# Forward pass of transformer layers with recurrent, windowed and sparse attention mixers

A Trainium2 kernel in Tile, and a series of changes to it. Each change is traced through the code, then its result is given.

The kernel runs a small stack of mixer and feed-forward layers over 512, later 256, tokens on one core. Most weight blocks arrive by `nc.sync` DMA in tiles of tag `raw`; `wchunk` rounds them to an F32R part `hi` and keeps the remainder in `lo`, and each product with such a pair is three matmuls accumulated in PSUM (`mmW`, `mmX`). PSUM is eight one-slot tags, `b0` to `b7`, handed out in turn by the `ring` helpers; SBUF tiles share slots by pool and tag. The framework derives waits from the tiles that instructions read and write, and gives a slot to the next tile of its tag only after every access to the old one has ended. Modulation vectors `adaT` are computed in chunks by `ada_chunk`, placed between the recurrence and attention steps.

## The inputs

The reference program's inputs, by name, type and shape:

~~~text
x: float32 [1, 256, 1024]
c: float32 [1, 1024]
ctx: float32 [1, 256, 1024]
c_ctx: float32 [1024]
w_ada: float32 [2, 1024, 6144]
b_ada: float32 [2, 6144]
g_pre_mix: float32 [2, 1024]
g_post_mix: float32 [2, 1024]
g_pre_ff: float32 [2, 1024]
g_post_ff: float32 [2, 1024]
w_in_even: float32 [1, 1024, 2688]
w_in_odd: float32 [1, 1024, 2304]
w_out: float32 [2, 1024, 1024]
w_ff1: float32 [2, 1024, 4096]
w_ff2: float32 [2, 4096, 1024]
a_mu_prev: float32 [1, 1920]
a_mu_next: float32 [1, 1920]
a_w0: float32 [1, 2, 512]
a_w2: float32 [1, 2, 64, 512]
a_a0: float32 [1, 2, 512]
a_a2: float32 [1, 2, 64, 512]
a_g2: float32 [1, 128, 512]
a_k_k: float32 [1, 512]
a_k_a: float32 [1, 512]
a_r_k: float32 [1, 8, 64]
a_gn_w: float32 [1, 512]
a_gn_b: float32 [1, 512]
b_sink: float32 [1, 8]
c_rpb: float32 [1, 8, 15, 31]
d_q_gain: float32 [1, 64]
d_k_gain: float32 [1, 64]
norm_mix_w_2: float32 [1, 1024]
w_in_2: float32 [1, 1024, 6424]
cmp_pe_k_2: float32 [1, 32, 64]
cmp_w1_k_2: float32 [1, 2048, 256]
cmp_w2_k_2: float32 [1, 256, 64]
cmp_pe_v_2: float32 [1, 32, 64]
cmp_w1_v_2: float32 [1, 2048, 256]
cmp_w2_v_2: float32 [1, 256, 64]
w_nsa_branch_2: float32 [1, 512, 1024]
ret_gn_w_2: float32 [1, 4, 256]
w_ret_branch_2: float32 [1, 1024, 1024]
w_mix_out_2: float32 [1, 1024, 1024]
norm_ffn_w_2: float32 [1, 1024]
w_ffn_up_2: float32 [1, 1024, 5632]
ffn_conv_w_2: float32 [1, 3, 5632]
ffn_conv_b_2: float32 [1, 5632]
w_ffn_down_2: float32 [1, 2816, 1024]
norm_final_w_2: float32 [1024]
~~~

## The kernel

This version passes the check below. Parts that the changes do not touch are left out, as marked.

~~~python
import math
from contextlib import ExitStack
import numpy as np
import concourse.bass as bass
import concourse.tile as tile
from concourse import mybir
from concourse._compat import with_exitstack
F32 = mybir.dt.float32
F32R = mybir.dt.float32r
AF = mybir.ActivationFunctionType
OP = mybir.AluOpType
AX = mybir.AxisListType
PSUM = bass.MemoryType.PSUM
NEG = -1e30
EPS = 1e-6
GN_EPS = 64e-5
CDEC = math.exp(-0.5)
def _const_tables():
    f = np.float32
    p = np.arange(128)
    out = {}
    out["ident"] = np.eye(128)
# ... lines 23 to 30 left out
    def perm(partner):
        a = np.zeros((128, 128))
        for m in range(128):
            if partner[m] >= 0:
                a[partner[m], m] = 1.0
        return a
# ... lines 37 to 73 left out
    out["bandB"] = np.where(a + 128 - b <= 128, 0.0, NEG)
    out["causal"] = np.where(b <= a, 0.0, NEG)
    qc, kc = (p % 64)[:, None], np.arange(64)[None, :]
    ws = np.clip(qc - 8, 0, 48)
    out["colm"] = np.where((kc >= ws) & (kc < ws + 16), 0.0, NEG)[::-1]
    out["flip"] = (p[:, None] // 64 == p[None, :] // 64) & (p[:, None] % 64 + p[None, :] % 64 == 63)
    c = np.arange(16)
    cm, c01 = [], []
    for i in range(2):
        ok = (c[None, :] * 16 + 31 <= (p[:, None] + 128 * i)) & (c[None, :] < 15)
        cm.append(np.where(ok, 0.0, NEG))
        c01.append(ok.astype(float))
    out["cmpm"] = np.concatenate(cm, 1)
    out["m16"] = (p[:, None] // 16 == np.arange(8)[None, :]).astype(float)
    out["cmp01"] = np.concatenate(c01, 1)
    lg = np.log1p(-np.exp2(-5.0 - np.arange(4)))
    i = np.arange(256)[None, None, :]
    jj = p[:, None, None]
    dk = np.where(i >= jj, np.exp(lg[None, :, None] * np.maximum(i - jj, 0)), 0.0)
    out["decay"] = dk.reshape(128, 1024)
    return {k: np.ascontiguousarray(v, dtype=f) for k, v in out.items()}
_TAB = _const_tables()
_CGRP = {
    "c0": ["ident", "ones2", "hsel", "hsel2", "p_ax", "ax_cos", "ax_sin", "bandA", "bandB"],
    "c1": ["gm_f", "gm_b", "lv_f", "lv_b", "sc_f", "sc_b", "i64"],
    "c2": ["colm", "flip"],
    "c3": ["p_nsa", "p_ret", "nsa_cos", "nsa_sin", "ret_cos", "ret_sin", "causal", "cmpm", "cmp01", "m16", "decay"],
}
_COFF, _CSIZE = {}, {}
# ... lines 103 to 108 left out
_PV = {}
_pvn = 0
for _n, _len in [
    ("b_ada", 2 * 6144), ("g_pre_mix", 2048), ("g_post_mix", 2048), ("g_pre_ff", 2048), ("g_post_ff", 2048),
    ("a_mu_prev", 1920), ("a_mu_next", 1920), ("a_w0", 1024), ("a_a0", 1024), ("a_k_k", 512), ("a_k_a", 512),
    ("a_r_k", 512), ("a_gn_w", 512), ("a_gn_b", 512), ("d_q_gain", 128), ("d_k_gain", 128),
    ("ret_gn_w_2", 1024),
    ("ffn_conv_w_2", 3 * 5632), ("ffn_conv_b_2", 5632), ("c", 1024), ("c_ctx", 1024),
# ... lines 117 to 120 left out
_NPV = _pvn
@with_exitstack
def body(ctx: ExitStack, tc: tile.TileContext, A, out, dbg=None):
    nc = tc.nc
    V, S, G, T = nc.vector, nc.scalar, nc.gpsimd, nc.tensor
    R = lambda ap: ap.bitcast(F32)
    cp = ctx.enter_context(tc.tile_pool(name="cp", bufs=1))
    sm = ctx.enter_context(tc.tile_pool(name="sm", bufs=4))
    psp = ctx.enter_context(tc.tile_pool(name="psp", bufs=1, space=PSUM))
    def ring(*banks):
        n = [0]
        def take(name):
            b = banks[n[0] % len(banks)]
            n[0] += 1
            return psp.tile([128, 512], F32, name=name, tag=f"b{b}")
        return take
    B_D = ring(0, 1)
    B_S, B_P, B_O = ring(2, 3, 4), ring(5, 6), ring(7)
    B_N, B_A = ring(6, 7), ring(7)
# ... lines 140 to 142 left out
    B_PREP, B_INV, B_REC = ring(0, 1, 2), (ring(3), ring(4), ring(5)), ring(6)
    cst = {}
    def load_const(g, pool):
        t_ = pool.tile([128, _CSIZE[g]], F32, name="cst_" + g)
# ... lines 147 to 150 left out
    pv = cp.tile([128, _NPV], F32, name="pv")
    G.dma_start(pv, A["pvec"])
    load_const("c0", cp)
    ident = cst["ident"]
    def vec(n, i=0, k=None):
        o, w = _PV[n]
        return pv[:, o + i:o + (w if k is None else i + k)]
    neghalf = cp.tile([128, 16], F32, name="neghalf")
    G.memset(neghalf, -0.5)
    def rsqrt(x, scale, eps, n, name):
        r = sm.tile([128, n], F32, name=name, tag=f"rs{n}")
        G.tensor_scalar(r, x, scale, eps, op0=OP.mult, op1=OP.add)
        y = sm.tile([128, n], F32, name=name + "y", tag=f"rsy{n}")
# ... lines 164 to 166 left out
    def wraw(W, r0, kt, c0, n, name="raw"):
        t_ = hl[0].tile([128, 1024], F32, name=name, tag="raw", bufs=hl[1])
        v_ = t_[:, :kt * n].rearrange("p (k c) -> p k c", k=kt)
        nc.sync.dma_start(v_, W[r0:r0 + kt * 128, c0:c0 + n].rearrange("(k p) c -> p k c", p=128))
        return t_, v_
    def wchunk(W, r0, kt, c0, n):
        raw, _ = wraw(W, r0, kt, c0, n)
        hi = hl[0].tile([128, 1024], F32R, name="whi", tag="whi")
        lo = hl[0].tile([128, 1024], F32R, name="wlo", tag="wlo")
        tot = kt * n
        S.activation(hi[:, :tot], raw[:, :tot], AF.Copy)
        V.tensor_tensor(lo[:, :tot], raw[:, :tot], R(hi[:, :tot]), op=OP.subtract)
        r3 = lambda t_: t_[:, :tot].rearrange("p (k c) -> p k c", k=kt)
        return r3(hi), r3(lo)
    def wrows(W, r0, kt, c0, n=512):
        o = []
        for q in range(0, kt, 2):
# ... lines 184 to 186 left out
        return o
    def mmW(p_, wh, wl, xh, xl, first, last):
        T.matmul(p_, wh, xh, start=first, stop=False)
        T.matmul(p_, wh, xl, start=False, stop=False)
        T.matmul(p_, wl, xh, start=False, stop=last)
    def mmX(p_, xh, xl, wh, wl, first, last):
        T.matmul(p_, xh, wh, start=first, stop=False)
        T.matmul(p_, xh, wl, start=False, stop=False)
        T.matmul(p_, xl, wh, start=False, stop=last)
    def gemm_T(W, cols, xh, xl, evac, halves=0, toks=(0, 512), kt=8):
        lo_t, hi_t = toks
        i = 0
# ... lines 199 to 222 left out
    def split(dst_h, dst_l, src):
        S.activation(dst_h, src, AF.Copy)
        V.tensor_tensor(dst_l, src, R(dst_h), op=OP.subtract)
    adaT = [cp.tile([128, 48, 2], F32, name=f"adaT{l}") for l in range(2)]
    sT = cp.tile([128, 8, 32], F32, name="sT")
    G.memset(sT, 0.0)
    for i, n in enumerate(("c", "c_ctx")):
        th = sm.tile([128, 8], F32, name="sth", tag="sth", bufs=1)
        S.activation(th, vec(n), AF.Tanh, scale=0.5)
        t2 = sm.tile([128, 8], F32, name="sth2", tag="sth2", bufs=1)
        V.scalar_tensor_tensor(t2, th, 1.0, vec(n), op0=OP.add, op1=OP.mult)
        V.tensor_scalar(sT[:, :, i], t2, 0.5, None, op0=OP.mult)
    def ada_chunk(l, j, pool=None, bank=None):
        p_ = (bank or B_A)("psA")
        for q in range(4):
            kq, c0 = q % 2, q // 2 * 256
            if pool is None:
                _, w = wraw(A["w_ada"][l], kq * 512, 4, j * 512 + c0, 256, name="wada")
            else:
                w = pool.tile([128, 1024], F32, name="wada", tag="wada", bufs=4).rearrange("p (k c) -> p k c", k=4)
                nc.sync.dma_start(w, A["w_ada"][l][kq * 512:kq * 512 + 512, j * 512 + c0:j * 512 + c0 + 256]
                            .rearrange("(k p) c -> p k c", p=128))
            for g in range(4):
                T.matmul(p_[32 * g:32 * g + 32, c0:c0 + 256], sT[:, 4 * kq + g, :], w[:, g, :], start=kq == 0,
                         stop=kq == 1)
        r = sm.tile([128, 512], F32, name="adar", tag="junk4", bufs=1)
        S.activation(r, p_, AF.Copy)
        q_ = (bank or B_A)("psA2")
        for b in range(4):
            T.transpose(q_[:, b * 128:(b + 1) * 128], r[:, b * 128:(b + 1) * 128], ident)
        a_ = sm.tile([128, 4, 2], F32, name="adas", tag="adas", bufs=2)
        V.tensor_reduce(a_, q_.rearrange("p (b g r) -> p b r g", b=4, g=4)[:, :, 0:2, :], axis=AX.X, op=OP.add)
        o, _w = _PV["b_ada"]
        o += l * 48 + j * 4
        V.tensor_tensor(adaT[l][:, 4 * j:4 * j + 4, :], a_, pv[:, o:o + 4][:, :, None].to_broadcast([128, 4, 2]),
                        op=OP.add)
    def gain_vec(gname, l, part, who, name, o=0, n=8):
        t_ = cp.tile([128, n], F32, name=name)
        V.scalar_tensor_tensor(t_, adaT[l][:, 8 * part + o:8 * part + o + n, who], 1.0, vec(gname, 8 * l + o, n),
                               op0=OP.add, op1=OP.mult)
        return t_
    def bcast_rows(pool, tvec, name, tag, scale=1.0):
        o = pool.tile([128, 1024], F32, name=name, tag=tag)
# ... lines 266 to 272 left out
    def gain_rows(pool, gname, l, part, who, name, tag):
        t_ = sm.tile([128, 8], F32, name="gt_" + name, tag="gt", bufs=2)
        V.scalar_tensor_tensor(t_, adaT[l][:, 8 * part:8 * part + 8, who], 1.0, vec(gname, 8 * l, 8), op0=OP.add,
                               op1=OP.mult)
        return bcast_rows(pool, t_, "gr_" + name, tag)
    def gate_rows(pool, l, part, gname, who, name, tag):
        t_ = sm.tile([128, 8], F32, name="gt_" + name, tag="gt", bufs=2)
        V.tensor_tensor(t_, adaT[l][:, 8 * part:8 * part + 8, who], vec(gname, 8 * l, 8), op=OP.mult)
        return bcast_rows(pool, t_, "gr_" + name, tag, 32.0)
    def shift_rows(l, part, who, name):
        t_ = sm.tile([128, 8], F32, name="st_" + name, tag="gt", bufs=2)
# ... lines 284 to 286 left out
        o = sm.tile([8, 128], F32, name="s8_" + name, tag=f"s8{who}", bufs=1)
        V.tensor_copy(o, p_[0:8, 0:128])
        return o
    def rstd_of(pieces, name):
        ss = sm.tile([128, 2], F32, name="ss" + name, tag="ss")
        for i, ap in enumerate(pieces):
            junk = sm.tile([128, 1024], mybir.dt.bfloat16, name="junk", tag="junk4", bufs=1)
            S.activation(junk[:, :512], ap, AF.Square, accum_out=ss[:, i:i + 1])
        q = sm.tile([128, 1], F32, name="q" + name, tag="rs1")
        G.tensor_scalar(q, ss[:, 0:1], ss[:, 1:2], 1024 * EPS, op0=OP.add, op1=OP.add)
        r = sm.tile([128, 1], F32, name="r" + name, tag="rsy1")
        G.tensor_tensor(r, q, neghalf[:, :1], op=OP.pow)
        return r
    HS = (slice(0, 512), slice(512, 1024))
    def diag_of(r, name):
        d = sm.tile([128, 128], F32, name="dg" + name, tag="dg", bufs=2)
        V.tensor_scalar(d, ident, r, 32.0, op0=OP.mult, op1=OP.mult)
        return d
    def norm_T(pool, h, grow, s8, uh, ul, name):
        r = rstd_of([h[:, x] for x in HS], name)
        gx = pool.tile([128, 1024], F32, name="gx" + name, tag="gx")
        for x in HS:
            V.tensor_tensor(gx[:, x], h[:, x], grow[:, x], op=OP.mult)
        d = diag_of(r, name)
        for half in range(2):
            p_ = B_N("psN")
            if s8 is not None:
                for j in range(4):
                    f = 4 * half + j
                    T.matmul(p_[:, j * 128:(j + 1) * 128], s8, ident[0:8, f:f + 1].to_broadcast([8, 128]),
                             start=j == 0, stop=False, skip_group_check=True)
            for j in range(4):
                f = 4 * half + j
                T.matmul(p_[:, j * 128:(j + 1) * 128], gx[:, f * 128:(f + 1) * 128], d, start=s8 is None, stop=True,
                         skip_group_check=True)
            fs = slice(4 * half, 4 * half + 4)
            split(uh[:, fs, :], ul[:, fs, :], p_.rearrange("p (f t) -> p f t", f=4))
    def post_norm_add(pool, h, o_parts, grow, name):
        r = rstd_of(o_parts, name)
        t_ = pool.tile([128, 1024], F32, name="pn" + name, tag="xn")
        for x, ap in zip(HS, o_parts):
            V.tensor_tensor(t_[:, x], ap, grow[:, x], op=OP.mult)
        for x in HS:
            V.scalar_tensor_tensor(h[:, x], t_[:, x], r, h[:, x], op0=OP.mult, op1=OP.add)
    opened = []
    def opool(name, bufs=1, side=None):
        cm = tc.tile_pool(name=name, bufs=bufs, side=side)
        opened.append(cm)
        return cm, cm.__enter__()
    def cpool(*cms):
        for cm in cms:
            opened.remove(cm)
            cm.__exit__(None, None, None)
    def close_all():
        cpool(*opened[::-1])
    LAT, CTX = 0, 1
# ... lines 343 to 348 left out
    def hsrc(i):
        src = A["ctx"] if i < 2 else A["x"]
        return src[0, (i % 2) * 128:(i % 2) * 128 + 128, :]
    tok = lambda i: slice(i * 128, (i + 1) * 128)
    xT = un.tile([128, 8, 512], F32, name="xT", tag="xT", bufs=1)
    for i in range(4):
        h_ = un.tile([128, 1024], F32, name=f"hin{i}", tag="hin", bufs=3)
# ... lines 356 to 368 left out
    uh = up.tile([128, 8, 512], F32R, name="uh", tag="uh")
    ul = up.tile([128, 8, 512], F32R, name="ul", tag="ul")
    def modulated(kh):
        gs = {w: gain_vec("g_pre_mix", 0, 1, w, f"gs0{w}{kh}", 4 * kh, 4) for w in (LAT, CTX)}
        for j in range(4):
            f = 4 * kh + j
            u_ = un.tile([128, 512], F32, name="u_", tag="u_")
# ... lines 376 to 385 left out
    c0m = cp.tile([128, 15], F32, name="c0m")
    V.tensor_tensor(c0m, vec("a_mu_prev"), vec("a_mu_next"), op=OP.add)
    V.tensor_scalar(c0m, c0m, -1.0, 1.0, op0=OP.mult, op1=OP.add)
    lora = mix.tile([128, 3, 512], F32, name="lora")
    rkv = {}
    def pT_of(j):
        if j >= 12:
            return lora[:, j - 12, :]
        if j not in rkv:
            rkv[j] = mix.tile([128, 512], F32, name=f"rkv{j}", tag="rkv"[j // 4] + "T", bufs=4)
# ... lines 396 to 409 left out
    def rope_T(pool, x, pname, cname, sname):
        p_ = B_P("psR")
        T.matmul(p_[:, :256], cst[pname], x, start=True, stop=True)
        b_ = pool.tile([128, 256], F32, name="ropeb", tag="ropeb", bufs=2)
        V.tensor_tensor(b_, p_[:, :256], cst[sname], op=OP.mult)
        V.tensor_tensor(x, x, cst[cname], op=OP.mult)
        V.tensor_tensor(x, x, b_, op=OP.add)
    def v_rows(dst, src, n):
        p_ = B_P("psV")
        for i in range(n):
            T.transpose(p_[:, i * 128:(i + 1) * 128], src[:, i * 128:(i + 1) * 128], ident)
        S.activation(dst, p_[:, :n * 128].rearrange("p (i f) -> p i f", i=n), AF.Copy)
    def swap_halves(dst, src):
        V.tensor_copy(dst[0:64], src[64:128])
        V.tensor_copy(dst[64:128], src[0:64])
    def evac_b(tag, p_):
# ... lines 426 to 433 left out
        else:
            v_ = sm.tile([128, 512], F32, name="vtmp", tag="junk4", bufs=1)
# ... lines 436 to 459 left out
    qB = attB.tile([128, 4, 512], F32, name="qB")
    kB = attB.tile([128, 2, 512], F32, name="kB")
    vBn = attB.tile([128, 4, 128], F32, name="vBn")
# ... lines 463 to 465 left out
    def attn4(pool, heads, qf, kf, vf, nk, dst_h, dst_l, sink=None, bias=None, rq=None, flip=None):
        nt = nk // 128
        o_ = B_O("psO")
        for pr in range(2):
            hs = heads[2 * pr:2 * pr + 2]
            pts, nm = [], sm.tile([128, 2], F32, name="nm", tag="nm")
            for x, hd in enumerate(hs):
                p_ = B_S("psS")
                pts.append(p_)
                for kap, o in kf(hd):
                    T.matmul(p_[:, o:o + kap.shape[-1]], qf(hd), kap, start=True, stop=flip is None)
                if flip is not None:
                    ap, o, n = flip(hd)
                    T.matmul(p_[:, o:o + n], cst["flip"], ap, start=False, stop=True)
                if bias is not None:
                    for ap, o, n in bias(hd):
                        V.tensor_tensor(p_[:, o:o + n], p_[:, o:o + n], ap, op=OP.add)
                V.tensor_reduce(nm[:, x:x + 1], p_[:, :nk], axis=AX.X, op=OP.max, negate=True)
            if rq is not None:
                V.tensor_tensor(nm, nm, rq(hs), op=OP.mult)
            if sink is not None:
                V.tensor_tensor(nm, nm, sink(hs), op=OP.min)
            sums = sm.tile([128, 2], F32, name="sums", tag="sums")
            P = pool.tile([128, 2, nk], F32, name="P", tag="P", bufs=2)
            for x, hd in enumerate(hs):
                sc = 1.0 if rq is None else rq(hs)[:, x:x + 1]
                S.activation(P[:, x, :], pts[x][:, :nk], AF.Exp, bias=nm[:, x:x + 1], scale=sc,
                             accum_out=sums[:, x:x + 1])
            if sink is not None:
                es = sm.tile([128, 2], F32, name="es", tag="es")
                V.tensor_tensor(es, nm, sink(hs), op=OP.subtract)
                S.activation(es, es, AF.Exp)
                V.tensor_tensor(sums, sums, es, op=OP.add)
            V.reciprocal(sums, sums)
            for x in range(2):
                V.tensor_scalar(P[:, x, :], P[:, x, :], sums[:, x:x + 1], None, op0=OP.mult)
            for x, hd in enumerate(hs):
                tr = B_P("psP")
                for j in range(nt):
                    T.transpose(tr[:, j * 128:(j + 1) * 128], P[:, x, j * 128:(j + 1) * 128], ident)
                PT = pool.tile([128, nk], F32, name="PT", tag="PT", bufs=4)
                if x % 2:
                    V.tensor_copy(PT, tr[:, :nk])
                else:
                    S.activation(PT, tr[:, :nk], AF.Copy)
                for j in range(nt):
                    T.matmul(o_[x * 64:x * 64 + 64, pr * 128:pr * 128 + 128], vf(hd, j), PT[:, j * 128:(j + 1) * 128],
                             start=j == 0, stop=j == nt - 1)
        ov = o_[:, :256].rearrange("p (a t) -> p a t", a=2)
        S.activation(dst_h, ov, AF.Copy)
        V.tensor_tensor(dst_l, ov, R(dst_h), op=OP.subtract)
    moB = [mob.tile([128, 4, 512], F32R, name=n) for n in ("moBh", "moBl")]
    nsink = cp.tile([128, 8], F32, name="nsink")
    G.dma_start(nsink, bass.AP(tensor=A["b_sink"].tensor, offset=A["b_sink"].offset, ap=[[0, 128], [1, 8]]))
    V.tensor_scalar(nsink, nsink, -1.0, None, op0=OP.mult)
    def b_attn():
# ... lines 522 to 527 left out
                    def kf(hd):
                        t_ = kB[64 * (hd % 2):64 * (hd % 2) + 64, 0 if hd % 2 == g else 1, :]
                        return [(t_[:, 0:256], 0)] if seq == 0 else [(t_, 0)]
# ... lines 531 to 545 left out
    W2 = rw.tile([128, 512], F32, name="W2")
    A2 = rw.tile([128, 512], F32, name="A2")
    G2 = rw.tile([128, 512], F32, name="G2")
# ... lines 549 to 551 left out
    hw0 = mix.tile([128, 8], F32, name="hw0")
    ha0 = mix.tile([128, 8], F32, name="ha0")
    hka = mix.tile([128, 4], F32, name="hka")
    hkb = mix.tile([128, 4], F32, name="hkb")
# ... lines 556 to 561 left out
    def kappa(t):
        kk = kkt[t] = mix.tile([128, 512], F32, name=f"kk{t}", tag="kk", bufs=2)
        S.activation(kk, pT_of(4 + t), AF.Identity, scale=vec("a_k_k", t, 1))
        sq = rw.tile([128, 512], F32, name="sq", tag="sqk")
        V.tensor_tensor(sq, kk, kk, op=OP.mult)
        ssp = B_PREP("ssp")
        for i in range(4):
            T.matmul(ssp[:, i * 2:i * 2 + 2], sq[:, i * 128:(i + 1) * 128], cst["hsel"], start=True, stop=True)
        ssn = rw.tile([128, 8], F32, name="ssn", tag="ssn")
        V.tensor_scalar(ssn, ssp[:, 0:8], 1e-24, None, op0=OP.max)
        rsn = rw.tile([128, 8], F32, name="rsn", tag="rsn")
        G.tensor_tensor(rsn, ssn, neghalf[:, :8], op=OP.pow)
        p_ = B_PREP("psr")
        for i in range(4):
            T.transpose(p_[0:2, i * 128:(i + 1) * 128], rsn[:, i * 2:i * 2 + 2], ident)
        rnT = rw.tile([2, 512], F32, name="rnT", tag="sqk")
        V.tensor_copy(rnT, p_[0:2, :])
        p_ = B_PREP("psr")
        T.matmul(p_, cst["hsel2"][0:2, :], rnT, start=True, stop=True)
        V.tensor_tensor(kk, kk, p_, op=OP.mult)
        yNt[t] = mix.tile([128, 4, 128], F32, name=f"yN{t}", tag="yN", bufs=2)
        bvt[t] = mix.tile([128, 512], F32, name=f"bv{t}", tag="bv", bufs=2)
    NS0 = 6
    S0s = [rw.tile([128, 2, 64], F32, name=f"S0_{i}") for i in range(NS0)]
# ... lines 586 to 588 left out
    NY = 3
    TPs = [rw.tile([128, 2, 2, 2, 64], F32, name=f"TP{i}") for i in range(NY)]
    SPs = [rw.tile([128, 2, 2, 2, 64], F32, name=f"SP{i}") for i in range(NY)]
    for t_ in TPs + SPs:
        V.memset(t_, 0.0)
    HF = (slice(0, 64), slice(64, 128))
    hc = CDEC * 0.5
    c4 = lambda ap: ap.rearrange("p (c x) -> p c x", c=4)
    c22 = lambda ap: ap.rearrange("p (c e x) -> p c e x", c=2, e=2)
    def rwkv_par(n, t, d, s):
        nm = "f" if d == 0 else "b"
        y = n % NY
        pp, pi = B_PREP, B_INV[y]
        kk, bv, rT, kT, vT = kkt[t], bvt[t], pT_of(t), pT_of(4 + t), pT_of(8 + t)
        col = d * 4 + t
        x64 = slice(64 * d, 64 * d + 64)
        tk = slice(256 * s, 256 * s + 256)
        tl = lambda shape, name, tag, bufs=1: rw.tile(shape, F32, name=name, tag=tag, bufs=bufs)
        pw = pp("pw")[:, :256]
# ... lines 608 to 646 left out
        GK = tl([128, 2, 2, 2, 64], "GK", "GK", 2)
        Gt = tl([128, 2, 2, 2, 128], "Gt", f"Gt{y}")
        GA = tl([128, 2, 2, 64], "GA", f"GA{y}")
# ... lines 650 to 671 left out
        KX = tl([128, 2, 2, 128], "KX", f"KQ{y}")
        RHS = tl([128, 2, 2, 2, 64], "RHS", f"RHS{y}")
# ... lines 674 to 693 left out
        lv = cst["lv_" + nm]
        def lvb(i, sl=slice(0, 128)):
            return lv[sl, i * 64:(i + 1) * 64][:, None, :].to_broadcast([sl.stop - sl.start, 4, 64])
        Sx = tl([128, 2, 2, 64], "Sx", f"Qm{y}")
        TP, SP = TPs[y], SPs[y]
# ... lines 699 to 727 left out
        QM = tl([128, 4, 128], "QM", f"KQ{y}")
# ... lines 729 to 741 left out
    def rwkv_rec(n, t, d, s, st):
# ... lines 743 to 751 left out
        for c in order:
# ... lines 753 to 755 left out
            if s == 0 or c != order[-1]:
                S0 = S0s[s0n[0] % NS0]
                s0n[0] += 1
                for hh in range(2):
                    (S.copy if hh else V.tensor_copy)(S0[HF[hh], hh, :], yp[64:128, c, hh, :])
                    if s == 0 and c == order[-1]:
                        V.tensor_scalar(S0[HF[hh], hh, :], S0[HF[hh], hh, :], lam[HF[hh], c:c + 1], None, op0=OP.mult)
        if s == 0:
# ... lines 764 to 771 left out
    def gates_out(t):
        g_ = B_A("pg")
        T.matmul(g_, G2[:, t * 128:(t + 1) * 128], sgl, start=True, stop=True)
        gw = gwt[t] = rw.tile([128, 512], F32, name="gw", tag="gw")
        S.activation(gw, g_, AF.Identity, scale=vec("a_gn_w", t, 1))
        V.scalar_tensor_tensor(bvt[t], bvt[t], vec("a_gn_b", t, 1), g_, op0=OP.add, op1=OP.mult)
    gwt = [None] * 4
    def rwkv_out(t, ss=(0, 1)):
        i0, n = 2 * ss[0], 2 * len(ss)
        tk = slice(128 * i0, 128 * (i0 + n))
        y2 = yNt[t][:, i0:i0 + n, :]
        y3 = y2.rearrange("p i (h x) -> p (i h) x", h=2)
        yf = y2.rearrange("p i x -> p (i x)")
        mu = sm.tile([128, 8], F32, name="mu", tag="mu")
        V.tensor_reduce(mu[:, :2 * n], y3, axis=AX.X, op=OP.add)
        V.tensor_scalar(mu[:, :2 * n], mu[:, :2 * n], 1.0 / 64, None, op0=OP.mult)
        V.tensor_tensor(y3, y3, mu[:, :2 * n, None].to_broadcast([128, 2 * n, 64]), op=OP.subtract)
        sq = rw.tile([128, 512], F32, name="sqy", tag="sq")
        S.activation(sq[:, tk], yf, AF.Square)
        va = sm.tile([128, 8], F32, name="va", tag="va")
        V.tensor_reduce(va[:, :2 * n], sq[:, tk].rearrange("p (h x) -> p h x", x=64), axis=AX.X, op=OP.add)
        rs = rsqrt(va[:, :2 * n], 1.0 / 64, GN_EPS, 2 * n, "gn")
        V.tensor_tensor(y3, y3, rs[:, :, None].to_broadcast([128, 2 * n, 64]), op=OP.mult)
        p_ = B_A("pyt")
        for i in range(n):
            T.transpose(p_[:, i * 128:(i + 1) * 128], y2[:, i, :], ident)
        o_ = rw.tile([128, 512], F32, name="ya", tag="sq")
        V.tensor_tensor(o_[:, tk], p_[:, :128 * n], gwt[t][:, tk], op=OP.mult)
        G.tensor_tensor(o_[:, tk], o_[:, tk], bvt[t][:, tk], op=OP.add)
        split(moA[0][:, t, tk], moA[1][:, t, tk], o_[:, tk])
    moA = [mob.tile([128, 4, 512], F32R, name=n) for n in ("moAh", "moAl")]
    later = [(0, j) for j in range(4, 12)] + [(1, j) for j in range(4)]
    n = 0
    for t in range(4):
        if t == 0:
            kappa(0)
        for s in range(2):
            for d in range(2):
# ... lines 810 to 812 left out
                for a in later[len(later) * (n - 1) // 16:len(later) * n // 16]:
                    ada_chunk(*a)
                if n % 4 == 0:
                    gates_out(t)
                if t and n % 4 == 2:
                    rwkv_out(t - 1)
                if t < 3 and n % 4 == 3:
                    kappa(t + 1)
    rwkv_out(3)
    cpool(cm_rw, cm_mix)
    if dbg == "mix0":
        for t in range(8):
            m_ = (moA if t < 4 else moB)[0]
            nc.sync.dma_start(out[0, 128 * (t % 2):128 * (t % 2) + 128, (t // 2) * 256:(t // 2) * 256 + 256],
                              R(m_[:, t % 4, 256:512]))
        close_all()
        return
    cm_res, res = opool("res", side="right")
    cm_res, res = opool("res", side="right")
    cm_u, up = opool("u1", side="right")
    cm_un, un = opool("un1", side="right")
    h = [res.tile([128, 1024], F32, name=f"h{i}", tag=f"h{i}") for i in range(4)]
    for i in range(4):
        G.dma_start(h[i], hsrc(i))
    def proj_rows(W, x_of, tiles, done, order=(0, 1, 2, 3), between=None):
        ps = {i: B_O0("pso") for i in tiles}
        for n_, q in enumerate(order):
            wh, wl = wchunk(W, q * 256, 2, 0, 512)
            for i in tiles:
                for k in range(2):
                    mmX(ps[i], *x_of(2 * q + k, i), wh[:, k, :], wl[:, k, :], n_ + k == 0, n_ == 3 and k == 1)
        if between is not None:
            between()
        ws = wrows(W, 0, 8, 512)
        for i in tiles:
            p_ = B_O1("pso")
            for k in range(8):
                mmX(p_, *x_of(k, i), *ws[k], k == 0, k == 7)
            done(i, [ps[i], p_])
    def ff1_evac(pool, hh, hl_, p_, n):
        r_ = pool.tile([128, n], F32, name="ffr", tag="ffr", bufs=2)
# ... lines 854 to 857 left out
    def new_u():
        return (up.tile([128, 8, 512], F32R, name="uh", tag="uh"), up.tile([128, 8, 512], F32R, name="ul", tag="ul"))
# ... lines 860 to 863 left out
    uh, ul = new_u()
    def after_mix0(i, parts):
        post_norm_add(un, h[i], parts, gr[who(i)], f"pm0{i}")
        norm_T(un, h[i], gn[who(i)], s8[who(i)], uh[:, :, tok(i)], ul[:, :, tok(i)], f"f0{i}")
    def x_mix0(k, i):
        m_ = moA if k < 4 else moB
        return [m_[q][:, k % 4, i * 128:(i + 1) * 128] for q in range(2)]
    def more_weights():
        cm_hx[0], hl[0] = opool("hlx", bufs=4, side="left")
    cm_hx = [None]
    proj_rows(A["w_out"][0], x_mix0, range(4), after_mix0, (2, 3, 0, 1), more_weights)
    cpool(cm_hx[0], cm_hl, cm_mob)
    cm_hl, hl[0] = opool("hl1", bufs=5, side="left")
    hl[1] = 4
    cm_ff, ff = opool("ff0", side="left")
    gr = {w: gate_rows(un, 0, 5, "g_post_ff", w, f"f0{w}", f"grow{w}") for w in (CTX, LAT)}
    acc = ff.tile([128, 4, 1024], F32, name="acc")
    def ff1_block(l, b, n, halves):
        hh = ff.tile([128, 4, n], F32R, name="hh", tag="hh", bufs=2)
        hl_ = ff.tile([128, 4, n], F32R, name="hlo", tag="hlo", bufs=2)
        gemm_T(A["w_ff1"][l], [(b * 512 + j * 128, 128, j) for j in range(4)], uh, ul,
               lambda j, p_: ff1_evac(ff, hh[:, j, :], hl_[:, j, :], p_[:, :n], n), halves=halves, toks=(0, n))
        return hh, hl_
    nxt = ff1_block(0, 0, 512, 2)
    for b in range(8):
        hh, hlo = nxt
# ... lines 890 to 920 left out
    moh = mop.tile([128, 8, 256], F32R, name="mo1h")
    mol = mop.tile([128, 8, 256], F32R, name="mo1l")
    kC = mx.tile([128, 4, 512], F32, name="kC")
    qC = mx.tile([128, 4, 256], F32, name="qC")
    vC = mx.tile([128, 4, 512], F32, name="vC")
    kD = mx.tile([128, 2, 512], F32, name="kD")
    qD = mx.tile([128, 4, 256], F32, name="qD")
    vD = mx.tile([128, 4, 128], F32, name="vD")
    W_in = A["w_in_odd"][0]
    def rows_gemm(W, c0, n, tiles, evac):
        ws = wrows(W, 0, 8, c0, n)
        for i in tiles:
            p_ = B_D("psX")
            for k in range(8):
                mmX(p_[:, :n], uh[:, k, i * 128:(i + 1) * 128], ul[:, k, i * 128:(i + 1) * 128], *ws[k], k == 0, k == 7)
            evac(i, p_)
    gemm_T(W_in, [(512 + t * 128, 128, t) for t in range(4)], uh, ul, lambda t, p_: S.activation(kC[:, t, :], p_, AF.Copy),
           halves=2)
    gemm_T(W_in, [(t * 128, 128, t) for t in range(4)], uh, ul,
           lambda t, p_: S.activation(qC[:, t, :], p_[:, :256], AF.Copy, scale=0.125), toks=(256, 512))
    rows_gemm(W_in, 1024, 512, range(4), lambda i, p_: S.activation(vC[:, i, :], p_, AF.Copy))
    load_const("c2", mx)
    rpb = A["c_rpb"][0]
    ssq = mx.tile([128, 2, 8], F32, name="ssq")
    ssk = mx.tile([128, 4, 2], F32, name="ssk")
    rT_ = mx.tile([128, 8, 219], F32, name="rpbT")
    for ql in range(2):
        nc.sync.dma_start(rT_[64 * ql:64 * ql + 64], bass.AP(
            tensor=rpb.tensor, offset=rpb.offset + (5 - ql) * 31 + 15 - 63, ap=[[1, 64], [465, 8], [1, 219]]))
    def c_attn(i, g):
        bC = mx.tile([128, 4, 256], F32, name="bC", tag="bC", bufs=2)
        r0 = rT_[:, 4 * g:4 * g + 4, 62 * (1 - i):62 * (1 - i) + 157]
        rows = bass.AP(tensor=r0.tensor, offset=r0.offset, ap=[list(r0.ap[0]), [219, 4], [31, 4], [1, 64]])
        G.tensor_tensor(bC.rearrange("p x (r c) -> p x r c", r=4), rows,
                        cst["colm"][:, None, None, :].to_broadcast([128, 4, 4, 64]), op=OP.add)
        half = lambda hd: slice(64 * (hd % 2), 64 * (hd % 2) + 64)
        ts_ = slice(i * 128, (i + 1) * 128)
        attn4(at, [4 * g + x for x in range(4)], lambda hd: qC[half(hd), hd // 2, ts_],
              lambda hd: [(kC[half(hd), hd // 2, :], 0)], lambda hd, j: vC[:, j, hd * 64:hd * 64 + 64], 512,
              moh[:, 2 * g:2 * g + 2, ts_], mol[:, 2 * g:2 * g + 2, ts_],
              flip=lambda hd: (bC[:, hd % 4, :], 256, 256))
    for i in range(2):
        for g in range(2):
            c_attn(i, g)
    def evac_qd(t, p_):
        S.activation(qD[:, t, :], p_[:, :256], AF.Identity, scale=vec("d_q_gain"))
        sq = sm.tile([128, 512], F32, name="sqd", tag="junk4", bufs=1)
        S.activation(sq[:, :256], p_[:, :256], AF.Square)
        s_ = B_P("pssq")
        for i in range(2):
            T.matmul(s_[:, i * 2:i * 2 + 2], sq[:, i * 128:(i + 1) * 128], cst["hsel"], start=True, stop=True)
        V.tensor_copy(ssq[:, :, 2 * t:2 * t + 2], s_[:, 0:4].rearrange("p (i x) -> p i x", i=2))
        rope_T(sm, qD[:, t, :], "p_ax", "ax_cos", "ax_sin")
    def evac_kvd(tag, p_):
        if tag == "v":
            v_ = sm.tile([128, 512], F32, name="vtmp", tag="junk4", bufs=1)
# ... lines 977 to 980 left out
        sq = sm.tile([128, 512], F32, name="sqd", tag="junk4", bufs=1)
# ... lines 982 to 990 left out
        rkT = sm.tile([2, 512], F32, name="rkT", tag="junk4", bufs=1)
# ... lines 992 to 999 left out
    rqd = mx.tile([128, 2, 8], F32, name="rqd")
    r_ = rsqrt(ssq.rearrange("p i x -> p (i x)"), 1.0, 64 * EPS, 16, "rq")
    V.tensor_copy(rqd.rearrange("p i x -> p (i x)"), r_)
    for i in range(2):
        for g in range(2):
            ts_ = slice(i * 128, (i + 1) * 128)
            half = lambda hd: slice(64 * (hd % 2), 64 * (hd % 2) + 64)
            attn4(at, [4 * g + x for x in range(4)], lambda hd: qD[half(hd), hd // 2, ts_],
                  lambda hd: [(kD[half(hd), 0 if hd % 2 == g else 1, :], 0)],
                  lambda hd, j: vD[:, j, g * 64:g * 64 + 64], 512,
                  moh[:, 4 + 2 * g:6 + 2 * g, ts_], mol[:, 4 + 2 * g:6 + 2 * g, ts_],
                  rq=lambda hs: rqd[:, i, hs[0]:hs[0] + 2])
            for x in range(2):
                ada_chunk(1, 4 + 4 * i + 2 * g + x, bank=B_D)
    cpool(cm_at, cm_mx)
    cpool(cm_u)
    cm_u, up = opool("u2", side="right")
    cm_un, un = opool("un2", side="right")
    def new_u2():
        return (up.tile([128, 8, 256], F32R, name="uh", tag="uh"), up.tile([128, 8, 256], F32R, name="ul", tag="ul"))
# ... lines 1020 to 1024 left out
    uh, ul = new_u2()
    tok = lambda i: slice(i * 128, (i + 1) * 128)
    def after_mix1(i, parts):
        post_norm_add(un, hx[i], parts, grm, f"pm1{i}")
        norm_T(un, hx[i], gnf, s8f, uh[:, :, tok(i)], ul[:, :, tok(i)], f"f1{i}")
    proj_rows(A["w_out"][1], lambda k, i: (moh[:, k, tok(i)], mol[:, k, tok(i)]), range(2), after_mix1)
    cpool(cm_mo)
    cm_ff, ff = opool("ff1", side="left")
    nxt = ff1_block(1, 0, 256, 0)
    pacc = [[B_F4("pf4") for ch in range(2)] for i in range(2)]
    for b in range(8):
        hh, hlo = nxt
        if b < 7:
            nxt = ff1_block(1, b + 1, 256, 0)
        ws = [wrows(A["w_ff2"][1], b * 512, 4, ch * 512) for ch in range(2)]
        for i in range(2):
            for ch in range(2):
                for k in range(4):
                    mmX(pacc[i][ch], hh[:, k, tok(i)], hlo[:, k, tok(i)], *ws[ch][k], b == 0 and k == 0,
                        b == 7 and k == 3)
            if b == 7:
                post_norm_add(un, hx[i], pacc[i], grf, f"pf1{i}")
# ... lines 1047 to 1053 left out
    def drow(pool, n, name, tag):
        t_ = pool.tile([128, 1024], F32, name=name, tag=tag)
        G.dma_start(t_, bass.AP(tensor=A[n].tensor, offset=A[n].offset, ap=[[0, 128], [1, 1024]]))
        return t_
# ... lines 1058 to 1063 left out
    oTh = ss_.tile([128, 4, 256], F32R, name="oTh")
    oTl = ss_.tile([128, 4, 256], F32R, name="oTl")
# ... lines 1066 to 1068 left out
    qN = ns.tile([128, 4, 256], F32, name="qN")
    kN = ns.tile([128, 2, 2, 256], F32, name="kN")
    vN = ns.tile([128, 2, 2, 128], F32, name="vN")
    XC = ns.tile([128, 2, 16, 2, 16], F32, name="XC")
    gN = ns.tile([128, 2, 24], F32, name="gN")
    G.memset(XC, 0.0)
    def evac_cmp(x, p_):
# ... lines 1076 to 1082 left out
        V.tensor_tensor(XC[:, x].rearrange("p j g c -> p j (g c)"), XC[:, x].rearrange("p j g c -> p j (g c)"),
                        pe[:, :, None].to_broadcast([128, 16, 32]), op=OP.add)
    def evac_n(tag, p_):
        nm, t = tag
        if nm == "c":
            evac_cmp(t, p_)
        elif nm == "q":
            S.activation(qN[:, t, :], p_[:, :256], AF.Copy, scale=0.125)
            rope_T(sm, qN[:, t, :], "p_nsa", "nsa_cos", "nsa_sin")
        elif nm == "k":
            S.activation(kN[:, t, 0, :], p_[:, :256], AF.Copy)
            rope_T(sm, kN[:, t, 0, :], "p_nsa", "nsa_cos", "nsa_sin")
            swap_halves(kN[:, t, 1, :], kN[:, t, 0, :])
        else:
            v_ = sm.tile([128, 512], F32, name="vtmp", tag="junk4", bufs=1)
# ... lines 1098 to 1100 left out
    gemm_T(W_in, [(768, 128, ("k", 0)), (896, 128, ("v", 0)), (1024, 128, ("k", 1)), (1152, 128, ("v", 1))]
           + [(t * 128, 128, ("q", t)) for t in range(4)], uh, ul, evac_n, toks=(0, 256))
    wg = wchunk(W_in, 0, 8, 1280, 24)
    for i in range(2):
        p_ = B_D("psg")
        for k in range(8):
            mmX(p_[:, :24], uh[:, k, tok(i)], ul[:, k, tok(i)], wg[0][:, k, :], wg[1][:, k, :], k == 0, k == 7)
        S.activation(gN[:, i, :], p_[:, :24], AF.Tanh, scale=0.5)
        V.tensor_scalar(gN[:, i, :], gN[:, i, :], 0.5, 0.5, op0=OP.mult, op1=OP.add)
    hid = B_P("hid")
    for x, nm in enumerate("kv"):
# ... lines 1112 to 1119 left out
    hx_ = ns.tile([128, 128], F32, name="hx_")
    hq = ns.tile([128, 128], F32, name="hq")
# ... lines 1122 to 1127 left out
    hidk = ns.tile([128, 2, 32], F32, name="hidk")
    V.tensor_scalar(hidk.rearrange("p a b -> p (a b)"), hq[:, 0:64], 0.5, None, op0=OP.mult)
    hidv = ns.tile([128, 2, 2, 4, 16], F32, name="hidv")
# ... lines 1131 to 1133 left out
    w2k = ns.tile([128, 2, 2, 64], F32, name="w2k")
    w2v = ns.tile([128, 2, 64], F32, name="w2v")
# ... lines 1136 to 1143 left out
    kcb = ns.tile([128, 2, 2, 16], F32, name="kcb")
# ... lines 1145 to 1147 left out
    vcb = ns.tile([128, 8, 64], F32, name="vcb")
    V.tensor_tensor(vcb, pc[:, 64:128][:, None, :].to_broadcast([128, 8, 64]),
                    cst["m16"][:, :, None].to_broadcast([128, 8, 64]), op=OP.mult)
    def n_attn(i):
# ... lines 1152 to 1157 left out
        Pc = at.tile([128, 8, 16], F32, name="Pc", tag="Pc")
        bc = lambda n: cst[n][:, 16 * i:16 * i + 16][:, None, :].to_broadcast([128, 8, 16])
        V.tensor_tensor(Pc, sc[:, :128].rearrange("p (h c) -> p h c", h=8), bc("cmpm"), op=OP.add)
        mx_ = sm.tile([128, 8], F32, name="mxc", tag="mu")
# ... lines 1162 to 1164 left out
        su = sm.tile([128, 8], F32, name="suc", tag="va")
# ... lines 1166 to 1172 left out
        PcT = at.tile([128, 128], F32, name="PcT", tag="PcT")
        S.activation(PcT, tp[:, :128], AF.Copy)
        for g in range(2):
            o_ = B_O("psO")
            for pr in range(2):
# ... lines 1178 to 1181 left out
                nm = sm.tile([128, 4], F32, name="nmn", tag="nmn")
# ... lines 1183 to 1192 left out
                P = at.tile([128, 4, 256], F32, name="P", tag="P", bufs=2)[:, :, :nk]
                su = sm.tile([128, 4], F32, name="sun", tag="sun")
# ... lines 1195 to 1203 left out
                for x, hd in enumerate(hs):
# ... lines 1205 to 1210 left out
                    PT = at.tile([128, 512], F32, name="PT", tag="PT", bufs=2)
# ... lines 1212 to 1224 left out
    qk = ss_.tile([128, 2, 4, 256], F32, name="qk", tag="qk")
    vR = ss_.tile([128, 2, 1024], F32, name="vR", tag="vR")
    sgr = ss_.tile([128, 8, 256], F32, name="sgr")
    hg = cp.tile([128, 8], F32, name="hg")
    V.tensor_scalar(hg, vec("ret_gn_w_2"), 0.5, None, op0=OP.mult)
    def evac_r(j, p_):
        x, hd = divmod(j, 4)
        S.activation(qk[:, x, hd, :], p_[:, :256], AF.Copy, scale=1.0 if x == 0 else 128 ** -0.5)
        rope_T(sm, qk[:, x, hd, :], "p_ret", "ret_cos", "ret_sin")
# ... lines 1234 to 1237 left out
    def evac_g(j, p_):
        th = sm.tile([128, 256], F32, name="thg", tag="ropeb", bufs=2)
        S.activation(th, p_[:, :256], AF.Tanh, scale=0.5)
        V.scalar_tensor_tensor(th, th, 1.0, p_[:, :256], op0=OP.add, op1=OP.mult)
        S.activation(sgr[:, j, :], th, AF.Identity, scale=hg[:, j:j + 1])
    gemm_T(W_in, [(3352 + j * 128, 128, j) for j in range(8)], uh, ul, evac_g, toks=(0, 256))
    acc2 = [res.tile([128, 4, 256], F32, name=f"acc{q}", tag=f"h{q}") for q in range(2)]
    accv = lambda j: acc2[j // 4][:, j % 4, :]
    def gate_in(part, name):
        gm = ss_.tile([128, 8, 256], F32, name=name, tag="gm")
        def ev(j, p_):
            S.activation(gm[:, j, :], p_[:, :256], AF.Tanh, scale=0.5)
            G.tensor_scalar(gm[:, j, :], gm[:, j, :], 0.5, 0.5, op0=OP.mult, op1=OP.add)
# ... lines 1251 to 1257 left out
    orh = rt.tile([128, 8, 256], F32R, name="orh")
    orl = rt.tile([128, 8, 256], F32R, name="orl")
    oN = [rt.tile([128, 1024], F32, name=f"oN{i}") for i in range(2)]
    cm_r2, r2 = opool("r2", side="right")
    for hd in range(4):
        q_, k_ = qk[:, 0, hd, :], qk[:, 1, hd, :]
        PT = r2.tile([128, 2, 256], F32, name="PTr", tag="PTr", bufs=2)
# ... lines 1265 to 1271 left out
        mv = sm.tile([128, 2], F32, name="mv", tag="ss")
# ... lines 1273 to 1280 left out
        va = sm.tile([128, 2], F32, name="var", tag="nm")
        for i in range(2):
            o = oN[i][:, hd * 256:(hd + 1) * 256]
            V.tensor_scalar(o, p3[:, i, :], mv[:, i:i + 1], None, op0=OP.subtract)
            junk = sm.tile([128, 1024], mybir.dt.bfloat16, name="junk", tag="junk4", bufs=1)
# ... lines 1286 to 1295 left out
        o_ = r2.tile([128, 512], F32, name="orr", tag="orr", bufs=2)
# ... lines 1297 to 1300 left out
    mgh = ss_.tile([128, 8, 256], F32R, name="mgh", tag="qk")
    mgl = ss_.tile([128, 8, 256], F32R, name="mgl", tag="vR")
    def evac_yb(j, p_):
        t_ = r2.tile([128, 256], F32, name="yb", tag="yb", bufs=2)
        V.tensor_tensor(t_, p_[:, :256], gm[:, j, :], op=OP.mult)
        V.tensor_tensor(t_, t_, accv(j), op=OP.add)
        split(mgh[:, j, :], mgl[:, j, :], t_)
# ... lines 1308 to 1313 left out
    def after_mix2(i, parts):
        for q in range(2):
            V.tensor_tensor(hx[i][:, q * 512:(q + 1) * 512], hx[i][:, q * 512:(q + 1) * 512], parts[q], op=OP.add)
        norm_T(un, hx[i], gnf2, None, uh[:, :, tok(i)], ul[:, :, tok(i)], f"s1{i}")
# ... lines 1318 to 1328 left out
    def up_pair(j0, hh, hlo, o):
        wg, wv = [[wchunk(W_up, k0 * 128, 4, c, 256) for k0 in (0, 4)] for c in (j0 * 128, 2816 + j0 * 128)]
        for j in range(2):
# ... lines 1332 to 1337 left out
            cg = ff.tile([128, 256], F32, name="cg", tag="cg", bufs=2)
            cv = ff.tile([128, 256], F32, name="cv", tag="cv", bufs=2)
            conv(cg, p_[:, 0:256], j0 + j)
            conv(cv, p_[:, 256:512], 22 + j0 + j)
            th = ff.tile([128, 256], F32, name="th", tag="th", bufs=2)
# ... lines 1343 to 1346 left out
    def up_block(b):
        hh = ff.tile([128, 4, 256], F32R, name="hh", tag="hh", bufs=2)
        hlo = ff.tile([128, 4, 256], F32R, name="hlo", tag="hlo", bufs=2)
# ... lines 1350 to 1364 left out
    for i in range(2):
# ... lines 1366 to 1368 left out
        V.tensor_tensor(grow_ := un.tile([128, 1024], F32, name=f"o{i}", tag="gx"), hx[i], grow, op=OP.mult)
# ... lines 1370 to 1373 left out
_INS = ["x", "ctx", "w_ada", "w_in_even", "w_in_odd", "w_out", "w_ff1", "w_ff2", "a_w2", "a_a2", "a_g2", "b_sink",
# ... lines 1375 to 1386 left out
def kernel(**inputs):
# ... lines 1388 to 1391 left out
    aps = {n: nc.dram_tensor(f"in_{n}_dram", a.shape, mybir.dt.from_np(a.dtype), kind="ExternalInput").ap()
           for n, a in arrays.items()}
    out = nc.dram_tensor("out_0_dram", (1, 256, 1024), F32, kind="ExternalOutput").ap()
# ... lines 1395 to 1399 left out
~~~

## The check

Each version is built for the chip and then run in the instruction-level simulator with its race detector on. The run must end, and the outputs must be finite and agree with the reference within bounds. A version can fail by a data race (a PSUM bank conflict among them), a semaphore race, a deadlock, NaN or inf, wrong values, a read of memory that it has not written, or a refusal by the build. The simulator fills memory that was never written with NaN and refuses most reads of bytes that still belong to an earlier tile. Tile gives a tile its slot at its first write; tiles of one tag take their slots in the order in which the code first writes them, while other ready work may be reordered; a deadlock over slots is found when the kernel is built.

## Change 1, to the kernel above

~~~diff
--- before.py
+++ after.py
@@ -943,16 +943,15 @@
     rpb = A["c_rpb"][0]
     ssq = mx.tile([128, 2, 8], F32, name="ssq")
     ssk = mx.tile([128, 4, 2], F32, name="ssk")
-    rT_ = mx.tile([128, 8, 219], F32, name="rpbT")
-    for ql in range(2):
-        nc.sync.dma_start(rT_[64 * ql:64 * ql + 64], bass.AP(
-            tensor=rpb.tensor, offset=rpb.offset + (5 - ql) * 31 + 15 - 63, ap=[[1, 64], [465, 8], [1, 219]]))
     def c_attn(i, g):
-        bC = mx.tile([128, 4, 256], F32, name="bC", tag="bC", bufs=2)
-        r0 = rT_[:, 4 * g:4 * g + 4, 62 * (1 - i):62 * (1 - i) + 157]
-        rows = bass.AP(tensor=r0.tensor, offset=r0.offset, ap=[list(r0.ap[0]), [219, 4], [31, 4], [1, 64]])
-        G.tensor_tensor(bC.rearrange("p x (r c) -> p x r c", r=4), rows,
-                        cst["colm"][:, None, None, :].to_broadcast([128, 4, 4, 64]), op=OP.add)
+        bC = mx.tile([128, 4, 256], F32, name="bC", tag="bC", bufs=1)
+        for ql in range(2):
+            off = rpb.offset + 4 * g * 465 + (7 - 2 * i - ql) * 31 + 15 - 63
+            for x in range(4):
+                nc.sync.dma_start(bC[64 * ql:64 * ql + 64, x, :].rearrange("p (r c) -> p r c", r=4),
+                                  bass.AP(tensor=rpb.tensor, offset=off + x * 465, ap=[[1, 64], [31, 4], [1, 64]]))
+        G.tensor_tensor(bC.rearrange("p x (r c) -> p (x r) c", r=4), bC.rearrange("p x (r c) -> p (x r) c", r=4),
+                        cst["colm"][:, None, :].to_broadcast([128, 16, 64]), op=OP.add)
         half = lambda hd: slice(64 * (hd % 2), 64 * (hd % 2) + 64)
         ts_ = slice(i * 128, (i + 1) * 128)
         attn4(at, [4 * g + x for x in range(4)], lambda hd: qC[half(hd), hd // 2, ts_],
~~~

The shared table `rT_` is removed, and each `c_attn` call loads its bias windows from `rpb` by DMA into a single-buffered `bC`, adding `colm` in place. Two things are to be checked: whether `off` and the DMA pattern select the same elements as the old `rT_` window, and whether `bC` is refilled only after the previous call's `flip` matmuls have read it.

In the old code, partition `64 * ql` + p, head x, row r, column c held the `rpb` element at (5 - ql) * 31 + 15 - 63 + p + 465 * (4g + x), plus the window's 62 * (1 - i) + 31r + c. As 62 * (1 - i) is 31 * (2 - 2i), the row factor becomes 7 - 2i - ql + r. The new `off + x * 465` under `ap=[[1, 64], [31, 4], [1, 64]]` gives that same sum. Two `ql` times four `x` DMAs of 64 by 4 by 64 elements fill all 128 partitions and 1024 elements of `bC`. The add then reads and writes identical patterns of 16 blocks of 64, after all eight DMAs.

`bC` has one slot. One call's last readers are its four `flip` matmuls, `T.matmul(p_[:, o:o + n], cst["flip"], ap, start=False, stop=True)`, one per head. The next call's first write is a DMA, which gets the slot only after every access to the old tile, these matmuls included. They need score banks from `ring(2, 3, 4)`, freed by earlier softmax reads, and nothing of the next call, so the wait ends.

Verdict: it passes the check.

Result: the version passed the check.

## Change 2, to the kernel above

~~~diff
--- before.py
+++ after.py
@@ -769,12 +769,14 @@
                 S.activation(dst, src, AF.Copy)
             else:
                 V.tensor_tensor(dst, dst, src, op=OP.add)
-    def gates_out(t):
-        g_ = B_A("pg")
-        T.matmul(g_, G2[:, t * 128:(t + 1) * 128], sgl, start=True, stop=True)
-        gw = gwt[t] = rw.tile([128, 512], F32, name="gw", tag="gw")
-        S.activation(gw, g_, AF.Identity, scale=vec("a_gn_w", t, 1))
-        V.scalar_tensor_tensor(bvt[t], bvt[t], vec("a_gn_b", t, 1), g_, op0=OP.add, op1=OP.mult)
+    def gates_out(t, s=None):
+        tk = slice(0, 512) if s is None else slice(256 * s, 256 * s + 256)
+        g_ = B_A("pg")[:, tk]
+        T.matmul(g_, G2[:, t * 128:(t + 1) * 128], sgl[:, tk], start=True, stop=True)
+        if gwt[t] is None:
+            gwt[t] = rw.tile([128, 512], F32, name="gw", tag="gw")
+        S.activation(gwt[t][:, tk], g_, AF.Identity, scale=vec("a_gn_w", t, 1))
+        V.scalar_tensor_tensor(bvt[t][:, tk], bvt[t][:, tk], vec("a_gn_b", t, 1), g_, op0=OP.add, op1=OP.mult)
     gwt = [None] * 4
     def rwkv_out(t, ss=(0, 1)):
         i0, n = 2 * ss[0], 2 * len(ss)
@@ -812,13 +814,26 @@
                 n += 1
                 for a in later[len(later) * (n - 1) // 16:len(later) * n // 16]:
                     ada_chunk(*a)
+                if n == 14:
+                    gates_out(3, 0)
+                    rwkv_out(3, (0,))
                 if n % 4 == 0:
-                    gates_out(t)
+                    gates_out(t, None if t < 3 else 1)
                 if t and n % 4 == 2:
                     rwkv_out(t - 1)
                 if t < 3 and n % 4 == 3:
                     kappa(t + 1)
-    rwkv_out(3)
+    rwkv_out(3, (1,))
+    def proj0(tiles, cols, ps):
+        for q in (2, 3, 0, 1):
+            for ch in cols:
+                wh, wl = wchunk(A["w_out"][0], q * 256, 2, ch * 512, 512)
+                for i in tiles:
+                    for k in range(2):
+                        x = [(moA if q < 2 else moB)[a][:, 2 * (q % 2) + k, i * 128:(i + 1) * 128] for a in range(2)]
+                        mmX(ps[i, ch], *x, wh[:, k, :], wl[:, k, :], q + k == 2, q == 1 and k == 1)
+    ps0 = {(i, ch): B_O0("pso") for i in range(2) for ch in range(2)}
+    proj0((0, 1), (0, 1), ps0)
     cpool(cm_rw, cm_mix)
     if dbg == "mix0":
         for t in range(8):
@@ -865,14 +880,16 @@
     def after_mix0(i, parts):
         post_norm_add(un, h[i], parts, gr[who(i)], f"pm0{i}")
         norm_T(un, h[i], gn[who(i)], s8[who(i)], uh[:, :, tok(i)], ul[:, :, tok(i)], f"f0{i}")
-    def x_mix0(k, i):
-        m_ = moA if k < 4 else moB
-        return [m_[q][:, k % 4, i * 128:(i + 1) * 128] for q in range(2)]
-    def more_weights():
-        cm_hx[0], hl[0] = opool("hlx", bufs=4, side="left")
-    cm_hx = [None]
-    proj_rows(A["w_out"][0], x_mix0, range(4), after_mix0, (2, 3, 0, 1), more_weights)
-    cpool(cm_hx[0], cm_hl, cm_mob)
+    for i in range(2):
+        after_mix0(i, [ps0[i, 0], ps0[i, 1]])
+    cm_hx, hl[0] = opool("hlx", bufs=4, side="left")
+    for ch in range(2):
+        for i in (2, 3):
+            ps0[i, ch] = (B_O0 if ch else B_O1)("pso")
+        proj0((2, 3), (ch,), ps0)
+    for i in (2, 3):
+        after_mix0(i, [ps0[i, 0], ps0[i, 1]])
+    cpool(cm_hx, cm_hl, cm_mob)
     cm_hl, hl[0] = opool("hl1", bufs=5, side="left")
     hl[1] = 4
     cm_ff, ff = opool("ff0", side="left")
~~~

`gates_out` and `rwkv_out` for `t` of 3 run per sequence half, and the layer 0 output projection is rebuilt around `proj0`, with tiles 0 and 1 projected before `cm_rw` closes. Two things are to be checked: whether `gwt[3]` can take its `gw` slot where `n == 14` first writes it, and whether `q + k == 2` marks exactly the first `mmX` of each `ps0` group.

At `n == 14`, `t` is 3 and `n % 4 == 2`, so the code writes `gates_out(3, 0)`, then `rwkv_out(3, (0,))`, then `rwkv_out(2)`. Tag `gw` is requested without `bufs=`, and `opool` defaults to one slot, which is taken here for `rw`, whose opening line is left out. That slot belongs to `gwt[2]`, written at `n` of 12 and last read by the multiply with `gwt[t][:, tk]` inside `rwkv_out(2)`.

`B_A` is `ring(7)`, one bank with one slot. `gates_out(3, 0)` puts `pg` there, and `pg` stays at least until `S.activation(gwt[t][:, tk], g_, ...)` reads it. That activation is the first write of `gwt[3]` and waits for the `gw` slot of `gwt[2]`. `gwt[2]` is freed by the multiply in `rwkv_out(2)`, whose `pyt` stands behind `pg` and the `pyt` of `rwkv_out(3, (0,))` on bank 7, which `pg` holds. The circle is closed.

`q + k == 2` is true at `q` 2, `k` 0, but also at `q` 1, `k` 1, the eighth and last step, where a new start would discard seven slices. The deadlock is met first, because it appears when the kernel is built.

Verdict: it deadlocks.

Result: the version deadlocked.

~~~text
DeadlockException: Deadlock detected!
Tile gt_n01_6308 (needed by I-6309, InstTensorScalarPtr from kernel.py::275) is waiting for a slot of tag 'gt' of pool 'sm' (bufs=2); all of that tag's slots are held by gt_m00_6293, gt_m01_6278.
Tile wada_5806 (needed by I-5807, InstDMACopy from kernel.py::170) is waiting for a slot of tag 'raw' of pool 'hl0' (bufs=3); all of that tag's slots are held by wada_5788, wada_5794, wada_5800.
Tile gw_5518 (needed by I-5519, InstActivation from kernel.py::778) is waiting for a slot of tag 'gw' (without tag= or offset=, a tile's tag is its name) of pool 'rw' (bufs=1); all of that tag's slots are held by gw_5024.
Tile pyt_5534 (needed by I-5535, InstMatmult from kernel.py::799) is waiting for a slot of tag 'b7' of pool 'psp' (bufs=1); all of that tag's slots are held by pg_5516.
[cut]
~~~

## Change 3, to the kernel above

~~~diff
--- before.py
+++ after.py
@@ -1009,8 +1009,7 @@
                   lambda hd, j: vD[:, j, g * 64:g * 64 + 64], 512,
                   moh[:, 4 + 2 * g:6 + 2 * g, ts_], mol[:, 4 + 2 * g:6 + 2 * g, ts_],
                   rq=lambda hs: rqd[:, i, hs[0]:hs[0] + 2])
-            for x in range(2):
-                ada_chunk(1, 4 + 4 * i + 2 * g + x, bank=B_D)
+            ada_chunk(1, 8 + 2 * i + g, bank=B_D)
     cpool(cm_at, cm_mx)
     cpool(cm_u)
     cm_u, up = opool("u2", side="right")
@@ -1093,6 +1092,13 @@
             S.activation(kN[:, t, 0, :], p_[:, :256], AF.Copy)
             rope_T(sm, kN[:, t, 0, :], "p_nsa", "nsa_cos", "nsa_sin")
             swap_halves(kN[:, t, 1, :], kN[:, t, 0, :])
+        elif nm == "g":
+            th = sm.tile([128, 512], F32, name="thn", tag="junk4", bufs=1)
+            S.activation(th[0:24, :256], p_[0:24, :256], AF.Tanh, scale=0.5)
+            pg = B_P("pgn")
+            for i in range(2):
+                T.transpose(pg[:, 24 * i:24 * i + 24], th[0:24, 128 * i:128 * i + 128], ident[0:24, 0:24])
+            V.tensor_scalar(gN.rearrange("p i c -> p (i c)"), pg[:, 0:48], 0.5, 0.5, op0=OP.mult, op1=OP.add)
         else:
             v_ = sm.tile([128, 512], F32, name="vtmp", tag="junk4", bufs=1)
             S.activation(v_[:, :256], p_[:, :256], AF.Copy)
~~~

The layer 1 `ada_chunk` calls in the second attention loop go from two per iteration to one, covering chunks 8 to 11, and `evac_n` gains a `"g"` branch that fills `gN`. Two things are to be checked: whether every column of `adaT[1]` that later code reads is still written, and whether `gN` still receives its gates, given the tags that `gemm_T` passes to `evac_n`.

`ada_chunk(l, j)` writes `adaT[l][:, 4 * j:4 * j + 4, :]`. For layer 1, `later` supplies `(1, j)` for `j` of 0 to 3, columns 0 to 15, and the edited loop now supplies `8 + 2 * i + g`, chunks 8 to 11, columns 32 to 47. Chunks 4 to 7, columns 16 to 31, have lost their writer, and `adaT` is a `cp.tile` without a fill.

A part is eight columns, so these are parts 2 and 3. The calls `gain_vec("g_pre_mix", 0, 1, ...)` and `gate_rows(un, 0, 5, "g_post_ff", ...)` show the layout: shift, scale and gate of the mixer in parts 0 to 2, those of the feed-forward in 3 to 5. The mixer gate `grm` and the feed-forward shift `s8f`, which `after_mix1` uses, therefore come from never-written bytes of `adaT[1]`. The simulator refuses that read.

The printed `gemm_T` call passes tags `"k"`, `"v"` and `"q"` to `evac_n`, none of them `"g"`. `gN` is still filled by the `wg` loop, 24 columns for each `i`, so this place holds.

Verdict: it reads memory that it has not written, or goes out of bounds.

Result: the version read memory that it had not written, or went out of bounds.

~~~text
RuntimeError: Attempt to read data for sbuf tensor adaT1_71 (id: 10) accessed memory that's uninitialized
~~~
